# A change to a kernel

A Trainium2 kernel in raw Bass. Each change is traced through the code before it is run; then its result is given, and at the end why.

## The inputs

From the reference program:

~~~python
D_MODEL = 1024
BATCH = 1
SEQ = 256
DEPTH = 2
CHUNK = 64
GDN_HEADS = 4
GDN_DK = 128
GDN_DV = 128
CONV_WIDTH = 4
SWA_HEADS = 8
SWA_KV_HEADS = 2
SWA_DH = 64
SWA_WINDOW = 128
SWA_ROT_DIM = SWA_DH // 4
ROPE_THETA = 500000.0
RET_HEADS = 4
RET_DK = 256
RET_DV = 512
RET_THETA = 10000.0
FFN_DENSE = 2816
N_EXPERTS = 8
TOP_K = 2
FFN_EXPERT = 3584
ALPHA = (2.0 * DEPTH) ** 0.25
BETA = (8.0 * DEPTH) ** -0.25
LN_EPS = 1e-5
NORM_EPS = 1e-6
MASK_VALUE = -1e30
A_QK = GDN_HEADS * GDN_DK
A_V = GDN_HEADS * GDN_DV
B_Q = SWA_HEADS * SWA_DH
B_KV = SWA_KV_HEADS * SWA_DH
EVEN_WIDTHS = (2 * A_QK + A_V, A_V, GDN_HEADS, GDN_HEADS, B_Q, B_KV, B_KV)
EVEN_PROJ = 2 * A_QK + 2 * A_V + 2 * GDN_HEADS + B_Q + 2 * B_KV
D_MIX_EVEN = A_V + B_Q
RET_QK = RET_HEADS * RET_DK
RET_V = RET_HEADS * RET_DV
ODD_WIDTHS = (RET_QK, RET_QK, RET_V, RET_V)
ODD_PROJ = 2 * RET_QK + 2 * RET_V
kernel_name = "hybrid_gdn_swa_retention_moe_block"
~~~

The reference program's inputs, by name, type and shape:

~~~text
x: float32 [1, 256, 1024]
c: float32 [1, 1024]
positions: int32 [1, 256]
cond_w: float32 [2, 1024, 6144]
cond_b: float32 [2, 6144]
ln_w: float32 [2, 2, 1024]
ln_b: float32 [2, 2, 1024]
ev_w_in: float32 [1, 1024, 2824]
ev_conv_w: float32 [1, 4, 1536]
ev_a_log: float32 [1, 4]
ev_dt_bias: float32 [1, 4]
ev_gdn_norm_w: float32 [1, 128]
ev_sinks: float32 [1, 8]
ev_w_out: float32 [1, 1024, 1024]
ffn_w_up: float32 [1, 1024, 5632]
ffn_w_down: float32 [1, 2816, 1024]
od_w_in: float32 [1, 1024, 6144]
od_gn_w: float32 [1, 2048]
od_w_out: float32 [1, 2048, 1024]
moe_w_router: float32 [1, 1024, 8]
moe_b_router: float32 [1, 8]
moe_w_up: float32 [1, 8, 1024, 7168]
moe_w_down: float32 [1, 8, 3584, 1024]
~~~

## The kernel

This version passes the check below. Parts that the changes do not touch are left out, as marked.

~~~python
from contextlib import ExitStack
import numpy as np
import concourse.bass as bass
from concourse import mybir
ALU = mybir.AluOpType
ACT = mybir.ActivationFunctionType
AX = mybir.AxisListType
F32 = mybir.dt.float32
F32R = mybir.dt.float32r
I32 = mybir.dt.int32
P = 128
D = 1024
SEQ = 256
NT = SEQ // P
KC = D // P
CHUNK = 64
GH, GD = 4, 128
NTH = NT * GH
CONV_W = 4
QKV = 3 * GH * GD
# ... lines 21 to 23 left out
SROT = SD // 8
RH, RK, RV = 4, 256, 512
FFN = 2816
NE = 8
FFE = 3584
UNIT = 4096
RING = 3
PIECE = UNIT // 2
PART = UNIT // 4
BUFS = 3
ARENA = 25344
# ... lines 35 to 45 left out
NFREQ = RK // 2 + SROT
# ... lines 47 to 78 left out
    at, count, turn = {}, [0] * 8, 0
    def use(*key):
        nonlocal turn
        at[key] = (turn % 8, count[turn % 8])
# ... lines 83 to 89 left out
DOWN_COND = {0: 5, 2: 6, 3: 7}
OD_COND = {0: 8, 1: 9, 2: 10, 3: 11}
# ... lines 92 to 110 left out
def pe_order():
# ... lines 112 to 132 left out
    o += [("hT", 1, i) for i in (2, 3, 0, 1)]
    o += [("ev_out", u, t) for u in range(2) for t in range(NT)]
    o += [("hT", 2, i) for i in range(4)]
# ... lines 136 to 156 stand in the diff
    return o
N_UP = FFE // 256
N_DOWN = FFE // P // 4
N_UNITS = N_UP + N_DOWN
MAX_OVER = 2 * SEQ // (P + 1)
N_ITEMS = NE + MAX_OVER
def item_plan():
    at, count = {}, [0] * 8
    def use(bank, *key):
        at[key] = (bank, count[bank])
# ... lines 167 to 181 left out
class Steps:
    def __init__(self, eng, sem):
        self.eng, self.sem, self.n, self.base = eng, sem, 0, None
    def do(self, ins):
        ins.then_inc(self.sem, 1)
        self.n += 1
        return self.n
    def wait(self, n=None):
        n = self.n if n is None else n
        self.eng.wait_ge(self.sem, n if self.base is None else self.base + n)
    def then(self, ins):
        self.do(ins)
        self.wait()
SEMS = (
    "consts_in x_in c_in convw_in abw_in gates_in sinks_in bias_in gdnw_in ln_in gnw_in ret_in router_in late_in "
    "c_act pads_zero angle_ready trig_ready cond_acc h_ready gate_in gate_exp conv_done q_act k_act v_act squared "
# ... lines 198 to 204 stand in the diff
          ev_gdn_norm_w, ev_sinks, ev_w_out, ffn_w_up, ffn_w_down, od_w_in, od_gn_w, od_w_out,
          moe_w_router, moe_b_router, moe_w_up, moe_w_down, consts, out):
# ... lines 207 to 212 left out
    with ExitStack() as ctx:
        def sb(name, shape, dt=F32):
            return ctx.enter_context(nc.sbuf_tensor(name, shape, dt))
        S = {n: ctx.enter_context(nc.semaphore(n)) for n in SEMS}
# ... lines 217 to 220 left out
        ring = sb("ring", [P, RING * UNIT])
        xs = sb("xs", [P, NT, D])
        hs = sb("hs", [P, NT, D])
        mod = sb("mod", [P, 6 * D])
# ... lines 225 to 231 left out
        ident, ones = cpart["ident"], cpart["ones"]
# ... lines 233 to 235 left out
        def overlay(at, *specs):
            made = []
            with ExitStack() as place:
                if at:
                    place.enter_context(nc.sbuf_tensor(f"before_{specs[0][0]}", [P, at], F32))
                for name, shape, dt in specs:
                    made.append(place.enter_context(nc.sbuf_tensor(name, shape, dt)))
            return made
        W_AT, LO_AT, OWN_AT, TRIG_AT = 2 * D, 2 * D + 2 * BUFS * PART, 4 * D + 2 * BUFS * PART, ARENA - 2 * NT * NFREQ
        hT_hi, w_part, hT_lo = overlay(0, ("hT_hi", [P, KC, SEQ], F32R), ("w_part", [P, BUFS, 2, PART], F32R),
# ... lines 246 to 254 stand in the diff
            at = [0]
            def take(*dims):
# ... lines 257 to 266 left out
        def over_all(a, n):
            return a.unsqueeze(1).broadcast_to([P, n, a.shape[-1]])
# ... lines 269 to 286 left out
        X, Y = th(norm[:, 0:1024]), th(norm[:, 1024:2048])
# ... lines 288 to 305 left out
        sin_t, cos_t = trig[:, 0], trig[:, 1]
# ... lines 307 to 311 left out
        ab_w = tiny(KC, 8)
        gdnw = tiny(P)
        bias_rows = tiny(P)
        cT, eps_n, eps_ln = tiny(KC), tiny(1), tiny(1)
# ... lines 316 to 320 left out
        stats, aggr, rstd = tiny(NT, 2, 6), tiny(NT, 2), tiny(NT)
# ... lines 322 to 325 left out
        ret_d, gnw, r_qk, r_qT = low(RH, 2 * P), low(2, RV), low(NT, 2, RK), low(4, SEQ)
        r_s, r_y = low(3 * P), low(NT, RV)
        r_v = hs[:, :, :].rearrange("p t n -> p (t n)").rearrange("p (a t n) -> p a t n", a=2, t=NT)
        r_g = ln[:, :, :].rearrange("p t n -> p (t n)").rearrange("p (a t n) -> p a t n", a=2, t=NT)
        masks = carver(cst[:, 2 * P:])
        r_tmp = [masks(2, P) for _ in range(4)]
# ... lines 332 to 334 left out
        p_tok, pw_tok = er(NT, P), er(NT, P)
        pwT = mod[:, 4096:4096 + SEQ].rearrange("p (t s) -> p t s", t=NT)
        ye = acc
        ysum = arena[:, 0:W_AT].rearrange("p (t n) -> p t n", t=NT)
        strict, iota = mt(P), mt(P)
        late = mod[:, 0:2 * P]
        rw, rb = mt(KC, NE), mt(NE)
        logit, eq1, eq2, key_, l2 = (mt(NT, NE) for _ in range(5))
        m1, m2, i1, i2, e12, w1, w2 = (mt(NT) for _ in range(7))
        table, pick = mt(6, 2 * NE), mt(6, 2 * NE)
        picked, code, hot, item_no, cnt, over, rank_o = (mt(6), mt(2 * NE), mt(2 * NE), mt(1), mt(NE), mt(NE), mt(NE))
        over_hot, over_id = mt(3, NE), mt(3)
        TWO_PARTS = ("ffn_up", "od_qk")
        units, landed, last_in, before = {}, [0] * RING, [None] * RING, {}
# ... lines 349 to 405 left out
        def to_fill(pe, *key):
            b, n = fills[key]
            if n:
                pe.wait_ge(bank_free[b], n)
            return banks[b], bank_full[b]
        def filled(eng, *key):
            b, n = fills[key]
            eng.wait_ge(bank_full[b], n + 1)
            return banks[b], bank_free[b]
        def taken(eng, *key):
            b, n = fills[key]
            eng.wait_ge(bank_free[b], n + 1)
# ... lines 418 to 428 left out
        def slot_landed(eng, it, a):
            slot, n = a % RING, a // RING
            eng.wait_ge(weights_in[slot], it * (32 * SLOT_USES) + (landed[slot] + 32 * n + 32))
            return ring[:, slot * UNIT:(slot + 1) * UNIT]
        def split(eng, sem, it, n):
            eng.wait_ge(S[sem], it * (2 * N_UNITS) + ({"w_hi": N_PARTS, "w_lo": n_low["w_lo"]}[sem] + n))
# ... lines 435 to 528 left out
        def _(pe):
# ... lines 530 to 538 left out
            def cond(l, u):
                i = cond_n[0]
                cond_n[0] += 1
                bank, full = to_fill(pe, "cond", l, u)
                pe.wait_ge(S["cond_acc"], i + 1)
                mm(bank[:], ones, acc[:, i % 2], start=True, stop=True).then_inc(full, 1)
            def three(bank, lhs, rhs, start, stop):
                mm(bank, lhs[0], rhs[1], start=start, stop=False)
                mm(bank, lhs[1], rhs[0], start=False, stop=False)
                return mm(bank, lhs[0], rhs[0], start=False, stop=stop)
# ... lines 549 to 559 left out
            def part(*key):
                sem, count = low_mark[key]
                pe.wait_ge(S[sem], count)
                return [part_buffer(key, i) for i in range(2)]
            def project(key, stage, n=512):
                for j in range(4):
                    w = part(*key, j)
                    if j == 0:
                        outs = [to_fill(pe, *key, t) for t in range(NT)]
                    for t in range(NT):
                        taken(pe, "hT", stage, j // 2 * 2 + t)
                        bank, full = outs[t]
                        for k in range(2):
                            kk = 2 * j + k
                            last = three(bank[:, 0:n], [a[:, kk, t * P:(t + 1) * P] for a in (hT_hi, hT_lo)],
                                         [a[:, k] for a in w], kk == 0, kk == KC - 1)
                        if j == 3:
# ... lines 577 to 597 stand in the diff
                    w = part("ev_in", u, j)
# ... lines 599 to 605 left out
                    if j < 3:
                        last.then_inc(S["piece_used"], 1)
# ... lines 608 to 756 left out
            turn(1, lambda half, t: taken(pe, "pv", t) if half else pe.wait_ge(S["mix_ready"], t + 1), (2, 3, 0, 1))
# ... lines 758 to 766 stand in the diff
                        ch = 4 * i + j
# ... lines 768 to 772 left out
                        if j < parts - 1:
# ... lines 774 to 781 stand in the diff
                bank, full = to_fill(pe, "ffn_T", u)
                for j in range(2):
                    for t in range(NT):
                        last = nc.tensor.transpose(bank[:, (2 * j + t) * P:(2 * j + t + 1) * P],
                                                   ff_a[:, u % 2, t, j * P:(j + 1) * P], ident)
                last.then_inc(full, 1)
            for u in range(FFN // 256):
                project(("ffn_up", u), 2)
                if u - 1 in UP_COND:
# ... lines 791 to 852 stand in the diff
            bank, full = to_fill(pe, "rank")
            mask = [table[:, 2 + t, 0:NE] for t in range(NT)]
# ... lines 855 to 858 left out
            mm(bank[:, 2 * NE:3 * NE], ones, mask[1], start=False, stop=True).then_inc(full, 1)
            def gather(fill):
# ... lines 861 to 939 left out
        def _(act):
# ... lines 941 to 952 left out
            def cond(l, u):
                if l == 1:
                    if u < 10:
                        act.wait_ge(S["h_ready"], 8)
                    else:
                        act.wait_ge(S["ln_done"], 4)
                bank, free = filled(act, "cond", l, u)
                scale = 1.0 if u // 2 in (1, 4) else 0.0
                f(mod[:, 512 * u:512 * u + 512], bank[:], ACT.Copy, bias=scale).then_inc(free, 1)
            def copy(key, to, view=None, func=ACT.Copy, scale=1.0):
                bank, free = filled(act, *key)
                src = bank[:] if view is None else view(bank)
                f(to, src, func, scale=scale).then_inc(free, 1)
            def turned(stage, order=(0, 1, 2, 3)):
                for i in order:
                    half, t = i // 2, i % 2
                    bank, _ = filled(act, "hT", stage, i)
                    f(hT_hi[:, 4 * half:4 * half + 4, t * P:(t + 1) * P], bank[:].rearrange("p (k s) -> p k s", k=4),
                      ACT.Copy).then_inc(S["turn_hi"], 1)
            at = [0]
            def split_to(end):
                for key in split_order[at[0]:end]:
                    n = part_no[key]
                    if n >= BUFS:
                        part_read(act, split_order[n - BUFS])
                    f(part_buffer(key, 0), slot_part(act, key), ACT.Copy).then_inc(S["w_hi"], 1)
                at[0] = max(at[0], end)
            def split_ahead(*key):
                split_to(parts_ahead(key))
            heads = lambda b: b[:].rearrange("p (h j) -> p h j", h=GH)
# ... lines 983 to 988 stand in the diff
            split_to(BUFS)
# ... lines 990 to 1064 left out
            def deviations(var_ready, done, first, eps):
                for t in range(NT):
                    act.wait_ge(S[var_ready], first + t + 1)
                    f(rstd[:, t:t + 1], aggr[:, t, 1:2], ACT.Sqrt, bias=eps).then_inc(S[done], 1)
# ... lines 1069 to 1074 left out
            def ffn_turned(u):
                bank, _ = filled(act, "ffn_T", u)
                f(ffT_hi[:, 2 * u:2 * u + 2], bank[:].rearrange("p (j s) -> p j s", j=2), ACT.Copy) \
                    .then_inc(S["rows_hi"], 1)
            for u in range(FFN // 256):
                split_ahead("ffn_up", u)
                for t in range(NT):
                    if u >= 2:
                        taken(act, "ffn_up", u - 2, t)
                    bank, _ = filled(act, "ffn_up", u, t)
                    f(ff_s[:, u % 2, t], bank[:, 0:256], ACT.Silu).then_inc(S["ffn_silu"], 1)
                if u - 1 in UP_COND:
# ... lines 1087 to 1125 stand in the diff
            f(e12, e12, ACT.Exp).then_inc(S["route_exp"], 1)
            for half in range(2):
                bank, _ = filled(act, "gather", half)
                f(heT_hi[:, 4 * half:4 * half + 4], heads(bank), ACT.Copy).then_inc(S["tok_hi"], 1)
            def item(it, late=0):
                def take(key, to, view, func=ACT.Copy):
                    bank, free = item_filled(act, it, *key)
                    f(to, view(bank), func).then_inc(free, 1)
# ... lines 1134 to 1143 left out
                for u in range(N_UNITS):
                    if 1 <= u <= N_UP:
                        item_taken(act, it, "up", (u - 3) % N_UP, ago=int(u < 3))
                        bank, _ = item_filled(act, it, "up", u - 1)
                        f(e_s[:, (u - 1) % 2], bank[:, 0:256], ACT.Silu).then_inc(S["e_silu"], 1)
# ... lines 1149 to 1152 left out
                    if 1 <= u <= N_UP:
                        bank, _ = item_filled(act, it, "act_T", u - 1)
                        f(eT_hi[:, 2 * u - 2:2 * u], bank[:, 0:256].rearrange("p (j s) -> p j s", j=2),
                          ACT.Copy).then_inc(S["act_hi"], 1)
                    if u == N_UP + 1:
                        for half in range(2):
                            bank, _ = item_filled(act, it, "gather", half)
# ... lines 1160 to 1168 stand in the diff
            deviations("resid_var", "resid_rstd", 3 * NT, eps_ln)
        @block.vector
        def _(dve):
            V = Steps(dve, S["dve_step"])
            tt, ts, stt = nc.vector.tensor_tensor, nc.vector.tensor_scalar, nc.vector.scalar_tensor_tensor
            quad = lambda a, t: a[:, GH * t:GH * t + GH]
            heads = lambda b: b[:].rearrange("p (h j) -> p h j", h=GH)
# ... lines 1176 to 1229 left out
            def turned(stage, order=(0, 1, 2, 3)):
                for n, i in enumerate(order):
# ... lines 1232 to 1234 left out
                    to = (slice(None), slice(4 * half, 4 * half + 4), slice(t * P, (t + 1) * P))
                    tt(hT_lo[to], bank[:].rearrange("p (k s) -> p k s", k=4), hT_hi[to].bitcast(F32),
                       ALU.subtract).then_inc(free, 1)
            at = [0]
            def split_to(end):
                for key in split_order[at[0]:end]:
                    if low_mark[key][0] != "w_lo":
                        continue
                    dve.wait_ge(S["w_hi"], part_no[key] + 1)
                    tt(part_buffer(key, 1), slot_part(dve, key), part_buffer(key, 0).bitcast(F32),
                       ALU.subtract).then_inc(S["w_lo"], 1)
# ... lines 1246 to 1251 stand in the diff
                bank, free = filled(dve, *key)
                dve.wait_ge(S["rows_hi"], rows_n[0])
                hi, lo = to
                tt(lo, view(bank), hi.bitcast(F32), ALU.subtract).then_inc(free, 1)
# ... lines 1256 to 1268 left out
            def layer_norm(stage):
# ... lines 1270 to 1273 left out
                for t in range(NT):
                    V.wait()
                    nc.vector.bn_aggr(aggr[:, t], stats[:, t]).then_inc(S["resid_var"], 1)
                dve.wait_ge(S["ln_in"], 32 * (stage + 1))
                for t in range(NT):
                    dve.wait_ge(S["resid_rstd"], NT * stage + t + 1)
                    V.then(nc.vector.reciprocal(rstd[:, t:t + 1], rstd[:, t:t + 1]))
                    V.then(ts(hs[:, t], hs[:, t], aggr[:, t, 0:1], rstd[:, t:t + 1], ALU.subtract, ALU.mult))
# ... lines 1282 to 1287 stand in the diff
            modulate(0, 0)
            turned(0)
# ... lines 1290 to 1484 left out
            def ffn_turned(u):
                rows_turned(("ffn_T", u), [a[:, 2 * u:2 * u + 2] for a in (ffT_hi, ffT_lo)],
                            lambda b: b[:].rearrange("p (j s) -> p j s", j=2))
            for u in range(FFN // 256):
# ... lines 1489 to 1494 left out
                    tt(ff_a[:, u % 2, t], ff_s[:, u % 2, t], bank[:, 256:512], ALU.mult).then_inc(free, 1)
                if u in UP_COND:
# ... lines 1497 to 1505 stand in the diff
                for half in range(2):
                    residual(0, 5, ("ffn_down", t, half), t, half)
# ... lines 1508 to 1567 stand in the diff
            taken(dve, "router")
            iota8 = over_all(iota[:, 0:NE], NT)
# ... lines 1570 to 1577 left out
            tt(e12, m2, m1, ALU.subtract).then_inc(S["route_in"], 1)
# ... lines 1579 to 1592 left out
            V.do(nc.vector.tensor_copy(table[:, 0:2, 0:NE], places))
# ... lines 1594 to 1606 stand in the diff
                V.then(ts(over_hot[:, i], code[:, NE:], float(NE + i), None, ALU.is_equal))
                V.do(tt(over_hot[:, i], over_hot[:, i], iota[:, 0:NE], ALU.mult))
            V.wait()
# ... lines 1610 to 1642 stand in the diff
                    bank, free = item_filled(dve, it, "back", i)
                    to = ysum[:, i // 2, 512 * (i % 2):512 * (i % 2) + 512]
                    tt(to, to, bank[:], ALU.add).then_inc(free, 1)
            def item(it, late=0):
# ... lines 1647 to 1651 left out
                for u in range(N_UNITS):
# ... lines 1653 to 1664 left out
                    if 1 <= u <= N_UP:
                        dve.wait_ge(S["act_hi"], it * N_UP + u)
                        bank, free = item_filled(dve, it, "act_T", u - 1)
                        to = slice(2 * u - 2, 2 * u)
                        tt(eT_lo[:, to], bank[:, 0:256].rearrange("p (j s) -> p j s", j=2),
                           eT_hi[:, to].bitcast(F32), ALU.subtract).then_inc(free, 1)
# ... lines 1671 to 1685 stand in the diff
            add_back(dve.value_load(over_int[0:1, 3:4], min_val=0, max_val=MAX_OVER) + NE)
# ... lines 1687 to 1693 left out
        def _(pool):
# ... lines 1695 to 1721 left out
            def split_to(*key):
                end = parts_ahead(key)
                for k in split_order[at[0]:end]:
                    if low_mark[k][0] == "w_lo_pool":
                        pool.wait_ge(S["w_hi"], part_no[k] + 1)
                        tt(part_buffer(k, 1), slot_part(pool, k), part_buffer(k, 0).bitcast(F32),
                           ALU.subtract).then_inc(S["w_lo_pool"], 1)
                at[0] = end
# ... lines 1730 to 1750 left out
            for h in range(RH):
                pool.wait_ge(S["gnw_in"], 16 * min(h + 2, RH))
                split_to("od_g", h)
                for t in range(NT):
                    taken(pool, "od_g", h, t)
                    tt(r_g[:, h % 2, t], r_g[:, h % 2, t], gnw[:, h % 2], ALU.mult).then_inc(S["od_gate"], 1)
                if h + 2 < RH:
                    pool.wait_ge(S["od_gate"], NT * h + NT)
                    load_gnw(h + 2)
                if h == 0:
                    pool.wait_ge(S["h_ready"], 12)
# ... lines 1762 to 1773 stand in the diff
def kernel(**inputs):
# ... lines 1775 to 1785 left out
~~~

## The check

Each version is built for the chip and then run in the instruction-level simulator with its race detector on. The run must end, and the outputs must be finite and agree with the reference within bounds. A version can fail by a data race, a semaphore race, a deadlock, NaN or inf, wrong values, a read of memory that it has not written, or a refusal by the build. The simulator fills memory that was never written with NaN and refuses most reads of bytes that still belong to an earlier tile.

## Change 1, to the kernel above

~~~diff
--- before.py
+++ after.py
@@ -136,21 +136,18 @@
     for u in range(FFN // 256):
         o += [("ffn_up", u, t) for t in range(NT)] + ([("cond", 1, UP_COND[u - 1])] if u - 1 in UP_COND else [])
         o += [("ffn_T", u - 1)] if u else []
-    o += [("ffn_T", FFN // 256 - 1)]
-    o += [("ffn_down", t, h) for t in range(NT) for h in range(2)] + [("cond", 1, u) for u in DOWN_COND.values()]
+    o += [("ffn_down", t, h) for t in range(NT) for h in range(2)] + [("ffn_T", FFN // 256 - 1)] + [("cond", 1, u) for u in DOWN_COND.values()]
     o += [("hT", 3, i) for i in range(4)]
-    for h in range(RH + 1):
-        if h < RH:
-            o += [("od_qk", h, t) for t in range(NT)]
+    for h in range(RH):
+        o += [("od_qk", h, t) for t in range(NT)]
         if h:
-            o += [("cond", 1, OD_COND[h - 1])]
-            o += [("ret_y", h - 1, t) for t in range(NT)]
-        if h < RH:
-            o += [("od_v", h, t) for t in range(NT)] + [("ret_T", h, t) for t in range(NT)]
-            o += [("od_g", h, t) for t in range(NT)] + [("ret_s", h)]
+            o += [("cond", 1, OD_COND[h - 1])] + [("ret_y", h - 1, t) for t in range(NT)]
+        o += [("od_v", h, t) for t in range(NT)] + [("ret_T", h, t) for t in range(NT)]
+        o += [("od_g", h, t) for t in range(NT)] + [("ret_s", h)]
         if h:
             o += [("ret_yT", h - 1, t) for t in range(NT)]
-    o += [("od_out", t, h) for t in range(NT) for h in range(2)]
+    o += [("cond", 1, OD_COND[RH - 1])] + [("od_out", t, i) for t in range(NT) for i in range(2)]
+    o += [("ret_y", RH - 1, t) for t in range(NT)] + [("ret_yT", RH - 1, t) for t in range(NT)]
     o += [("hT", 4, i) for i in range(4)]
     o += [("router",), ("rank",)]
     o += [("gather", 0), ("gather", 1)]
@@ -198,7 +195,7 @@
     "qk_norm rope_done k_raw g_rhs b_rhs exp_row dec_exp e_col q_dec level_mask y0_ready score_sub sink_sub "
     "prob_exp sink_exp v_first ssq_ready o_rstd z_w mix_ready resid_var resid_rstd ln_done ffn_silu down_units "
     "od_rope od_gate ret_var ret_rstd ret_y route_in route_exp rank_in over_ready p_ready e_silu w_hi w_lo w_lo_pool "
-    "turn_hi rows_hi piece_used act_hi tok_hi back_zero out_done "
+    "turn_hi rows_hi nw_hi nw_lo zeroed piece_used act_hi tok_hi back_zero out_done "
     "dve_step last_step"
 ).split()
 def trunk(nc, x, c, positions, cond_w, cond_b, ln_w, ln_b, ev_w_in, ev_conv_w, ev_a_log, ev_dt_bias,
@@ -246,9 +243,10 @@
                                        ("hT_lo", [P, KC, SEQ], F32R))
         ffT_hi, ffT_lo = overlay(OWN_AT, ("ffT_hi", [P, FFN // P, SEQ], F32R), ("ffT_lo", [P, FFN // P, SEQ], F32R))
         yT_hi, yT_lo = overlay(OWN_AT, ("yT_hi", [P, RH * RV // P, SEQ], F32R), ("yT_lo", [P, RH * RV // P, SEQ], F32R))
-        w_hi, w_lo, eT_hi, eT_lo, heT_hi, heT_lo = overlay(
-            W_AT, *((n, [P, 3, PIECE], F32R) for n in ("w_hi", "w_lo")),
-            *((n, [P, FFE // P, P], F32R) for n in ("eT_hi", "eT_lo")), *((n, [P, KC, P], F32R) for n in ("heT_hi", "heT_lo")))
+        w_hi, eT_hi, w_lo, eT_lo, heT_hi, heT_lo = overlay(
+            W_AT, *((n + i, [P, *dims], F32R) for i in ("_hi", "_lo") for n, dims in (("w", (3, PIECE)), ("eT", (FFE // P, P)))),
+            *((n, [P, KC, P], F32R) for n in ("heT_hi", "heT_lo")))
+        nw_hi, nw_lo = overlay(TRIG_AT - 2 * KC * NE, *((n, [P, KC, NE], F32R) for n in ("nw_hi", "nw_lo")))
         MOE_AT = W_AT + 6 * PIECE + 2 * FFE + 2 * D
         arena = sb("arena", [P, ARENA])
         def carver(region):
@@ -577,21 +575,20 @@
                             last.then_inc(full, 1)
                     if j < 3:
                         last.then_inc(S["piece_used"], 1)
-            def narrow(region, t, w, start=True, stop=True):
+            def narrow(region, t):
                 for k in range(KC):
-                    for a in (hT_lo, hT_hi):
-                        last = mm(region, a[:, k, t * P:(t + 1) * P].bitcast(F32), w[:, k],
-                                  start=(k == 0 and a is hT_lo), stop=(k == KC - 1 and a is hT_hi))
+                    last = three(region, [a[:, k, t * P:(t + 1) * P] for a in (hT_hi, hT_lo)],
+                                 (nw_hi[:, k], nw_lo[:, k]), k == 0, k == KC - 1)
                 return last
             for u in FIRST_COND:
                 cond(0, u)
             turn(0, h_ready(0))
-            pe.wait_ge(S["abw_in"], 16)
+            pe.wait_ge(S["nw_lo"], 1)
             for t in range(NT):
                 for half in range(2):
                     taken(pe, "hT", 0, 2 * half + t)
                 bank, full = to_fill(pe, "ab", t)
-                narrow(bank[:, 0:8], t, ab_w).then_inc(full, 1)
+                narrow(bank[:, 0:8], t).then_inc(full, 1)
             for u, c_ in ((0, 4), (1, 5), (2, None)):
                 outs = [to_fill(pe, "ev_in", u, i) for i in range(4)]
                 for j in range(4):
@@ -758,9 +755,10 @@
             project(("ev_out", 0), 1)
             project(("ev_out", 1), 1)
             turn(2, h_ready(1))
-            def down(kind, lhs, n_units, n_chunks):
+            def down(kind, lhs, n_units, n_chunks, between):
                 outs = {(t, h): to_fill(pe, kind, t, h) for t in range(NT) for h in range(2)}
                 for i in range(n_units):
+                    between(i)
                     parts = unit_parts((kind, i))
                     for j in range(parts):
                         w = part(kind, i, j)
@@ -774,8 +772,6 @@
                             last.then_inc(S["piece_used"], 1)
                         elif i < n_units - 1:
                             last.then_inc(S["down_units"], 1)
-                    if kind == "ffn_down" and i - 1 in DOWN_COND:
-                        cond(1, DOWN_COND[i - 1])
             def ffn_turn(u):
                 for t in range(NT):
                     taken(pe, "ffn_up", u, t)
@@ -791,62 +787,71 @@
                     cond(1, UP_COND[u - 1])
                 if u:
                     ffn_turn(u - 1)
-            ffn_turn(FFN // 256 - 1)
-            for u in range(FFN // 256):
-                taken(pe, "ffn_T", u)
-            down("ffn_down", (ffT_hi, ffT_lo), 6, FFN // P)
+            def ffn_between(i):
+                if i == 1:
+                    ffn_turn(FFN // 256 - 1)
+                if i > 1 and i - 2 in DOWN_COND:
+                    cond(1, DOWN_COND[i - 2])
+                taken(pe, "ffn_T", min(2 * i + 1, FFN // 256 - 1))
+            down("ffn_down", (ffT_hi, ffT_lo), 6, FFN // P, ffn_between)
             turn(3, h_ready(2))
-            for h in range(RH + 1):
-                if h < RH:
-                    project(("od_qk", h), 3)
+            def weighted_values(g):
+                taken(pe, "ret_s", g)
+                for t in range(NT):
+                    taken(pe, "od_v", g, t)
+                for t in range(NT):
+                    bank, full = to_fill(pe, "ret_y", g, t)
+                    for j in range(t + 1):
+                        b0 = (0, P, 2 * P)[t + j]
+                        last = mm(bank[:], r_s[:, b0:b0 + P], r_v[:, g % 2, j], start=(j == 0), stop=(j == t))
+                    last.then_inc(full, 1)
+            def turn_rows(g):
+                for t in range(NT):
+                    pe.wait_ge(S["ret_y"], 2 * g + t + 1)
+                    bank, full = to_fill(pe, "ret_yT", g, t)
+                    for a in range(4):
+                        last = nc.tensor.transpose(bank[:, a * P:(a + 1) * P], r_y[:, t, a * P:(a + 1) * P], ident)
+                    last.then_inc(full, 1)
+            for h in range(RH):
+                project(("od_qk", h), 3)
                 if h:
                     cond(1, OD_COND[h - 1])
-                    g = h - 1
-                    taken(pe, "ret_s", g)
-                    for t in range(NT):
-                        taken(pe, "od_v", g, t)
-                    for t in range(NT):
-                        bank, full = to_fill(pe, "ret_y", g, t)
-                        for j in range(t + 1):
-                            b0 = (0, P, 2 * P)[t + j]
-                            last = mm(bank[:], r_s[:, b0:b0 + P], r_v[:, g % 2, j], start=(j == 0), stop=(j == t))
-                        last.then_inc(full, 1)
-                if h < RH:
-                    project(("od_v", h), 3)
-                    for t in range(NT):
-                        pe.wait_ge(S["od_rope"], 2 * h + t + 1)
-                        bank, full = to_fill(pe, "ret_T", h, t)
-                        for a in range(4):
-                            last = nc.tensor.transpose(bank[:, a * P:(a + 1) * P],
-                                                       r_qk[:, t, a // 2, (a % 2) * P:(a % 2 + 1) * P], ident)
-                        last.then_inc(full, 1)
-                    project(("od_g", h), 3)
-                    for t in range(NT):
-                        taken(pe, "ret_T", h, t)
-                    bank, full = to_fill(pe, "ret_s", h)
-                    for j, q0 in ((0, 0), (1, P)):
-                        for a in range(2):
-                            last = mm(bank[:, j * SEQ:j * SEQ + SEQ - q0], r_qT[:, 2 + a, j * P:(j + 1) * P],
-                                      r_qT[:, a, q0:SEQ], start=(a == 0), stop=(a == 1))
+                    weighted_values(h - 1)
+                project(("od_v", h), 3)
+                for t in range(NT):
+                    pe.wait_ge(S["od_rope"], 2 * h + t + 1)
+                    bank, full = to_fill(pe, "ret_T", h, t)
+                    for a in range(4):
+                        last = nc.tensor.transpose(bank[:, a * P:(a + 1) * P],
+                                                   r_qk[:, t, a // 2, (a % 2) * P:(a % 2 + 1) * P], ident)
                     last.then_inc(full, 1)
+                project(("od_g", h), 3)
+                for t in range(NT):
+                    taken(pe, "ret_T", h, t)
+                bank, full = to_fill(pe, "ret_s", h)
+                for j, q0 in ((0, 0), (1, P)):
+                    for a in range(2):
+                        last = mm(bank[:, j * SEQ:j * SEQ + SEQ - q0], r_qT[:, 2 + a, j * P:(j + 1) * P],
+                                  r_qT[:, a, q0:SEQ], start=(a == 0), stop=(a == 1))
+                last.then_inc(full, 1)
                 if h:
-                    for t in range(NT):
-                        pe.wait_ge(S["ret_y"], 2 * g + t + 1)
-                        bank, full = to_fill(pe, "ret_yT", g, t)
-                        for a in range(4):
-                            last = nc.tensor.transpose(bank[:, a * P:(a + 1) * P], r_y[:, t, a * P:(a + 1) * P], ident)
-                        last.then_inc(full, 1)
-            for h in range(RH):
-                for t in range(NT):
-                    taken(pe, "ret_yT", h, t)
-            down("od_out", (yT_hi, yT_lo), 4, RH * RV // P)
+                    turn_rows(h - 1)
+            cond(1, OD_COND[RH - 1])
+            def od_between(i):
+                if i == 1:
+                    weighted_values(RH - 1)
+                if i == 2:
+                    turn_rows(RH - 1)
+                for t in range(NT):
+                    taken(pe, "ret_yT", i, t)
+            down("od_out", (yT_hi, yT_lo), 4, RH * RV // P, od_between)
             turn(4, h_ready(3))
-            pe.wait_ge(S["router_in"], 32)
+            pe.wait_ge(S["nw_lo"], 2)
             for i in range(4):
                 taken(pe, "hT", 4, i)
             bank, full = to_fill(pe, "router")
             for t in range(NT):
-                last = narrow(bank[:, t * NE:(t + 1) * NE], t, rw)
+                last = narrow(bank[:, t * NE:(t + 1) * NE], t)
             last.then_inc(full, 1)
             pe.wait_ge(S["late_in"], 16)
             pe.wait_ge(S["rank_in"], 1)
@@ -983,6 +988,8 @@
             for i in range(2):
                 act.wait_ge(S["angle_ready"], i + 1)
                 f(trig[:, i], ang[i], ACT.Sin).then_inc(S["trig_ready"], 1)
+            act.wait_ge(S["abw_in"], 16)
+            f(nw_hi[:], ab_w, ACT.Copy).then_inc(S["nw_hi"], 1)
             for u in FIRST_COND:
                 cond(0, u)
             turned(0)
@@ -1087,39 +1094,50 @@
                     cond(1, UP_COND[u - 1])
                 if u:
                     ffn_turned(u - 1)
-            ffn_turned(FFN // 256 - 1)
             for i in range(6):
+                if i > 1 and i - 2 in DOWN_COND:
+                    cond(1, DOWN_COND[i - 2])
                 split_ahead("ffn_down", i)
-                if i - 1 in DOWN_COND:
-                    cond(1, DOWN_COND[i - 1])
+                if i == 0:
+                    ffn_turned(FFN // 256 - 1)
             deviations("resid_var", "resid_rstd", NT, eps_ln)
             turned(3)
-            for h in range(RH + 1):
-                if h < RH:
-                    split_ahead("od_qk", h)
+            def turned_rows(g):
+                for t in range(NT):
+                    bank, _ = filled(act, "ret_yT", g, t)
+                    f(yT_hi[:, 4 * g:4 * g + 4, t * P:(t + 1) * P], heads(bank), ACT.Copy).then_inc(S["rows_hi"], 1)
+            for h in range(RH):
+                split_ahead("od_qk", h)
                 if h:
                     cond(1, OD_COND[h - 1])
                     deviations("ret_var", "ret_rstd", NT * (h - 1), eps_n)
-                if h < RH:
-                    split_ahead("od_v", h)
-                    for t in range(NT):
-                        if h >= 2:
-                            filled(act, "ret_y", h - 2, NT - 1)
-                        copy(("od_v", h, t), r_v[:, h % 2, t])
-                    for t in range(NT):
-                        copy(("ret_T", h, t), r_qT[:, :, t * P:(t + 1) * P], heads)
-                    split_ahead("od_g", h)
-                    for t in range(NT):
-                        if h >= 2:
-                            act.wait_ge(S["ret_y"], 2 * (h - 2) + NT)
-                        copy(("od_g", h, t), r_g[:, h % 2, t], func=ACT.Silu)
+                split_ahead("od_v", h)
+                for t in range(NT):
+                    if h >= 2:
+                        filled(act, "ret_y", h - 2, NT - 1)
+                    copy(("od_v", h, t), r_v[:, h % 2, t])
+                for t in range(NT):
+                    copy(("ret_T", h, t), r_qT[:, :, t * P:(t + 1) * P], heads)
+                split_ahead("od_g", h)
+                for t in range(NT):
+                    if h >= 2:
+                        act.wait_ge(S["ret_y"], 2 * (h - 2) + NT)
+                    copy(("od_g", h, t), r_g[:, h % 2, t], func=ACT.Silu)
                 if h:
-                    for t in range(NT):
-                        bank, _ = filled(act, "ret_yT", h - 1, t)
-                        f(yT_hi[:, 4 * (h - 1):4 * h, t * P:(t + 1) * P], heads(bank), ACT.Copy) \
-                            .then_inc(S["rows_hi"], 1)
+                    turned_rows(h - 1)
+            cond(1, OD_COND[RH - 1])
             for i in range(4):
                 split_ahead("od_out", i)
+                if i == 0:
+                    deviations("ret_var", "ret_rstd", NT * (RH - 1), eps_n)
+                if i == 1:
+                    turned_rows(RH - 1)
+            act.wait_ge(S["router_in"], 32)
+            f(nw_hi[:], rw, ACT.Copy).then_inc(S["nw_hi"], 1)
+            filled(act, "od_out", 1, 1)
+            w = slot_landed(act, 0, 0)
+            for half in range(2):
+                f(w_hi[:, half], w[:, half * PIECE:(half + 1) * PIECE], ACT.Copy).then_inc(S["w_hi"], 1)
             deviations("resid_var", "resid_rstd", 2 * NT, eps_ln)
             turned(4)
             act.wait_ge(S["route_in"], 1)
@@ -1160,9 +1178,6 @@
                             f(heT_hi[:, 4 * half:4 * half + 4], heads(bank), ACT.Copy).then_inc(S["tok_hi"], 1)
                 for h in range(2):
                     take(("down", h), ye[:, h], lambda b: b[:])
-            w = slot_landed(act, 0, 0)
-            for half in range(2):
-                f(w_hi[:, half], w[:, half * PIECE:(half + 1) * PIECE], ACT.Copy).then_inc(S["w_hi"], 1)
             with act.Fori(0, NE) as it:
                 item(it)
             over_loop(act, lambda it: item(it, 1))
@@ -1246,6 +1261,10 @@
                 at[0] = max(at[0], end)
             def split_ahead(*key):
                 split_to(parts_ahead(key))
+            def rest(it, n, slot, buf):
+                split(dve, "w_hi", it, n + 1)
+                at = ring[:, slot * UNIT + (n % 2) * PIECE:slot * UNIT + (n % 2 + 1) * PIECE]
+                tt(w_lo[:, buf], at, w_hi[:, buf].bitcast(F32), ALU.subtract).then_inc(S["w_lo"], 1)
             rows_n = [0]
             def rows_turned(key, to, view):
                 rows_n[0] += 1
@@ -1282,6 +1301,10 @@
                     V.then(tt(hs[:, t], hs[:, t], ln[:, 0], ALU.mult))
                     tt(xs[:, t], hs[:, t], ln[:, 1], ALU.add).then_inc(S["ln_done"], 1)
                 dve.wait_ge(S["ln_done"], NT * stage + NT)
+            def narrow_lo(w, n):
+                dve.wait_ge(S["nw_hi"], n)
+                tt(nw_lo[:], w, nw_hi[:].bitcast(F32), ALU.subtract).then_inc(S["nw_lo"], 1)
+            narrow_lo(ab_w, 1)
             for u in FIRST_COND:
                 cond(0, u)
             dve.wait_ge(S["x_in"], 16)
@@ -1497,9 +1520,10 @@
                     cond(1, UP_COND[u])
                 if u:
                     ffn_turned(u - 1)
-            ffn_turned(FFN // 256 - 1)
             for i in range(6):
                 split_ahead("ffn_down", i)
+                if i == 0:
+                    ffn_turned(FFN // 256 - 1)
                 if i in DOWN_COND:
                     cond(1, DOWN_COND[i])
             for t in range(NT):
@@ -1508,60 +1532,70 @@
             layer_norm(1)
             modulate(1, 0)
             turned(3)
-            for h in range(RH + 1):
-                if h < RH:
-                    split_ahead("od_qk", h)
-                    for t in range(NT):
-                        bank, free = filled(dve, "od_qk", h, t)
-                        x1, x2 = (bank[:].rearrange("p (a n) -> p a n", a=2)[:, :, i * P:(i + 1) * P] for i in range(2))
-                        tabs = [over_all(a[:, t, 0:P], 2) for a in (cos_t, sin_t)]
-                        if NT * h + t:
-                            dve.wait_ge(S["od_rope"], NT * h + t)
-                        V.do(tt(r_tmp[0], x1, tabs[0], ALU.mult))
-                        V.do(tt(r_tmp[1], x2, tabs[1], ALU.mult))
-                        V.do(tt(r_tmp[2], x2, tabs[0], ALU.mult))
-                        tt(r_tmp[3], x1, tabs[1], ALU.mult).then_inc(free, 1)
-                        taken(dve, "od_qk", h, t)
-                        if h:
-                            filled(dve, "ret_T", h - 1, t)
-                        V.do(tt(r_qk[:, t, :, 0:P], r_tmp[0], r_tmp[1], ALU.subtract))
-                        tt(r_qk[:, t, :, P:2 * P], r_tmp[2], r_tmp[3], ALU.add).then_inc(S["od_rope"], 1)
+            def rotate(h):
+                for t in range(NT):
+                    bank, free = filled(dve, "od_qk", h, t)
+                    x1, x2 = (bank[:].rearrange("p (a n) -> p a n", a=2)[:, :, i * P:(i + 1) * P] for i in range(2))
+                    tabs = [over_all(a[:, t, 0:P], 2) for a in (cos_t, sin_t)]
+                    if NT * h + t:
+                        dve.wait_ge(S["od_rope"], NT * h + t)
+                    V.do(tt(r_tmp[0], x1, tabs[0], ALU.mult))
+                    V.do(tt(r_tmp[1], x2, tabs[1], ALU.mult))
+                    V.do(tt(r_tmp[2], x2, tabs[0], ALU.mult))
+                    tt(r_tmp[3], x1, tabs[1], ALU.mult).then_inc(free, 1)
+                    taken(dve, "od_qk", h, t)
+                    if h:
+                        filled(dve, "ret_T", h - 1, t)
+                    V.do(tt(r_qk[:, t, :, 0:P], r_tmp[0], r_tmp[1], ALU.subtract))
+                    tt(r_qk[:, t, :, P:2 * P], r_tmp[2], r_tmp[3], ALU.add).then_inc(S["od_rope"], 1)
+            def head_norm(g):
+                for t in range(NT):
+                    bank, _ = filled(dve, "ret_y", g, t)
+                    V.then(nc.vector.bn_stats(stats[:, t, 0], bank[:]))
+                    nc.vector.bn_aggr(aggr[:, t], stats[:, t, 0]).then_inc(S["ret_var"], 1)
+                for t in range(NT):
+                    dve.wait_ge(S["ret_rstd"], NT * g + t + 1)
+                    V.then(nc.vector.reciprocal(rstd[:, t:t + 1], rstd[:, t:t + 1]))
+                    if g:
+                        filled(dve, "ret_yT", g - 1, t)
+                    bank, free = filled(dve, "ret_y", g, t)
+                    ts(r_y[:, t], bank[:], aggr[:, t, 0:1], rstd[:, t:t + 1], ALU.subtract, ALU.mult).then_inc(free, 1)
+                    taken(dve, "ret_y", g, t)
+                    dve.wait_ge(S["od_gate"], NT * g + t + 1)
+                    tt(r_y[:, t], r_y[:, t], r_g[:, g % 2, t], ALU.mult).then_inc(S["ret_y"], 1)
+            def turned_rows(g):
+                for t in range(NT):
+                    to = (slice(None), slice(4 * g, 4 * g + 4), slice(t * P, (t + 1) * P))
+                    rows_turned(("ret_yT", g, t), (yT_hi[to], yT_lo[to]), heads)
+            dve.wait_ge(S["ret_in"], 16)
+            for h in range(RH):
+                split_ahead("od_qk", h)
+                rotate(h)
                 if h:
-                    g = h - 1
-                    for t in range(NT):
-                        bank, _ = filled(dve, "ret_y", g, t)
-                        V.then(nc.vector.bn_stats(stats[:, t, 0], bank[:]))
-                        nc.vector.bn_aggr(aggr[:, t], stats[:, t, 0]).then_inc(S["ret_var"], 1)
-                    for t in range(NT):
-                        dve.wait_ge(S["ret_rstd"], NT * g + t + 1)
-                        V.then(nc.vector.reciprocal(rstd[:, t:t + 1], rstd[:, t:t + 1]))
-                        if g:
-                            filled(dve, "ret_yT", g - 1, t)
-                        bank, free = filled(dve, "ret_y", g, t)
-                        ts(r_y[:, t], bank[:], aggr[:, t, 0:1], rstd[:, t:t + 1], ALU.subtract, ALU.mult).then_inc(free, 1)
-                        taken(dve, "ret_y", g, t)
-                        dve.wait_ge(S["od_gate"], NT * g + t + 1)
-                        tt(r_y[:, t], r_y[:, t], r_g[:, g % 2, t], ALU.mult).then_inc(S["ret_y"], 1)
-                if h < RH:
-                    split_ahead("od_v", h)
-                    split_ahead("od_g", h)
-                    cond(1, OD_COND[h])
-                    dve.wait_ge(S["ret_in"], 16)
-                    bank, free = filled(dve, "ret_s", h)
-                    V.do(tt(r_s[:, 0:2 * P], bank[:, 0:2 * P], ret_d[:, h], ALU.mult))
-                    tt(r_s[:, 2 * P:3 * P], bank[:, 2 * P:3 * P], ret_d[:, h, 0:P], ALU.mult).then_inc(free, 1)
+                    head_norm(h - 1)
+                split_ahead("od_v", h)
+                split_ahead("od_g", h)
+                cond(1, OD_COND[h])
+                bank, free = filled(dve, "ret_s", h)
+                V.do(tt(r_s[:, 0:2 * P], bank[:, 0:2 * P], ret_d[:, h], ALU.mult))
+                tt(r_s[:, 2 * P:3 * P], bank[:, 2 * P:3 * P], ret_d[:, h, 0:P], ALU.mult).then_inc(free, 1)
                 if h:
-                    for t in range(NT):
-                        to = (slice(None), slice(4 * (h - 1), 4 * h), slice(t * P, (t + 1) * P))
-                        rows_turned(("ret_yT", h - 1, t), (yT_hi[to], yT_lo[to]), heads)
+                    turned_rows(h - 1)
             for i in range(4):
                 split_ahead("od_out", i)
+                if i == 0:
+                    head_norm(RH - 1)
+                if i == 1:
+                    turned_rows(RH - 1)
             for t in range(NT):
                 for half in range(2):
                     residual(1, 2, ("od_out", t, half), t, half)
             layer_norm(2)
             modulate(1, 3)
+            narrow_lo(rw, 2)
             turned(4)
+            for n in range(2):
+                rest(0, n, 0, n)
             dve.wait_ge(S["late_in"], 16)
             bank, free = filled(dve, "router")
             tt(logit, bank[:, 0:NT * NE].rearrange("p (t e) -> p t e", t=NT), over_all(rb, NT), ALU.add).then_inc(free, 1)
@@ -1594,13 +1628,37 @@
             V.do(ts(table[:, 0:2, NE:], places, -float(P), None, ALU.add))
             nc.vector.tensor_copy(cnt, bank[:, NT * NE:NT * NE + NE]).then_inc(free, 1)
             taken(dve, "rank")
+            V.do(nc.vector.memset(item_no, 0.0))
+            V.do(nc.vector.tensor_copy(code[:, 0:NE], iota[:, 0:NE]))
+            V.then(nc.vector.memset(code[:, NE:], -1.0))
+            def build():
+                V.then(ts(hot, code, item_no, None, ALU.is_equal))
+                V.do(ts(item_no, item_no, 1.0, None, ALU.add))
+                V.then(tt(pick, table, over_all(hot, 6), ALU.mult))
+                V.then(nc.vector.tensor_reduce(picked, pick, AX.X, ALU.add))
+                for t in range(NT):
+                    V.do(ts(p_tok[:, t], iota, picked[:, t:t + 1], picked[:, 2 + t:3 + t], ALU.is_equal, ALU.mult))
+                for t in range(NT):
+                    last = ts(pw_tok[:, t], iota, picked[:, t:t + 1], picked[:, 4 + t:5 + t], ALU.is_equal, ALU.mult)
+                    if t < NT - 1:
+                        V.do(last)
+                last.then_inc(S["p_ready"], 1)
+            def tokens_lo(half, bank_free_, count):
+                bank, free = bank_free_
+                dve.wait_ge(S["tok_hi"], count)
+                to = slice(4 * half, 4 * half + 4)
+                tt(heT_lo[:, to], heads(bank), heT_hi[:, to].bitcast(F32), ALU.subtract).then_inc(free, 1)
+            BUILD_STEPS = 7
+            n0 = V.n
+            build()
+            assert V.n - n0 == BUILD_STEPS
+            V.wait()
             V.then(ts(over, cnt, float(P), None, ALU.is_gt))
             src, dst = over, rank_o
             for d in (1, 2, 4):
                 V.do(nc.vector.tensor_copy(dst[:, 0:d], src[:, 0:d]))
                 V.then(tt(dst[:, d:], src[:, d:], src[:, 0:NE - d], ALU.add))
                 src, dst = dst, (cnt if dst is rank_o else rank_o)
-            V.do(nc.vector.tensor_copy(code[:, 0:NE], iota[:, 0:NE]))
             V.then(stt(code[:, NE:], src, float(NE), over, ALU.add, ALU.mult))
             V.then(ts(code[:, NE:], code[:, NE:], -1.0, None, ALU.add))
             for i in range(MAX_OVER):
@@ -1610,33 +1668,9 @@
             V.do(nc.vector.tensor_copy(over_int[0:1, 3:4], src[0:1, NE - 1:NE]))
             V.then(nc.vector.tensor_reduce(over_id, over_hot, AX.X, ALU.add))
             nc.vector.tensor_copy(over_int[0:1, 0:3], over_id[0:1, :]).then_inc(S["over_ready"], 1)
-            V.do(nc.vector.memset(item_no, 0.0))
-            for t in range(NT):
-                V.do(nc.vector.memset(ysum[:, t], 0.0))
-            nc.vector.memset(pwT, 0.0).then_inc(S["back_zero"], 1)
-            nc.vector.memset(ye[:], 0.0).then_inc(S["back_zero"], 1)
-            V.wait()
-            def build():
-                V.then(ts(hot, code, item_no, None, ALU.is_equal))
-                V.do(ts(item_no, item_no, 1.0, None, ALU.add))
-                V.then(tt(pick, table, over_all(hot, 6), ALU.mult))
-                V.then(nc.vector.tensor_reduce(picked, pick, AX.X, ALU.add))
-                for t in range(NT):
-                    V.do(ts(p_tok[:, t], iota, picked[:, t:t + 1], picked[:, 2 + t:3 + t], ALU.is_equal, ALU.mult))
-                for t in range(NT):
-                    last = ts(pw_tok[:, t], iota, picked[:, t:t + 1], picked[:, 4 + t:5 + t], ALU.is_equal, ALU.mult)
-                    if t < NT - 1:
-                        V.do(last)
-                last.then_inc(S["p_ready"], 1)
-            BUILD_STEPS = 7
-            n0 = V.n
-            build()
-            assert V.n - n0 == BUILD_STEPS
+            for half in range(2):
+                tokens_lo(half, filled(dve, "gather", half), 1 + half)
             steps_before = V.n
-            def rest(it, n, slot, buf):
-                split(dve, "w_hi", it, n + 1)
-                at = ring[:, slot * UNIT + (n % 2) * PIECE:slot * UNIT + (n % 2 + 1) * PIECE]
-                tt(w_lo[:, buf], at, w_hi[:, buf].bitcast(F32), ALU.subtract).then_inc(S["w_lo"], 1)
             def add_back(it):
                 for i in range(4):
                     item_taken(dve, it, "back", i, ago=1)
@@ -1671,15 +1705,7 @@
                     if u == N_UP + 1:
                         for half in range(2):
                             tokens_lo(half, item_filled(dve, it, "gather", half), it * 2 + (3 + half))
-            def tokens_lo(half, bank_free_, count):
-                bank, free = bank_free_
-                dve.wait_ge(S["tok_hi"], count)
-                to = slice(4 * half, 4 * half + 4)
-                tt(heT_lo[:, to], heads(bank), heT_hi[:, to].bitcast(F32), ALU.subtract).then_inc(free, 1)
-            for half in range(2):
-                tokens_lo(half, filled(dve, "gather", half), 1 + half)
-            for n in range(2):
-                rest(0, n, 0, n)
+            dve.wait_ge(S["zeroed"], NT)
             with dve.Fori(0, NE) as it:
                 item(it)
             over_loop(dve, lambda it: item(it, 1))
@@ -1762,12 +1788,18 @@
                     pool.dma_start(late, consts[:, N_FIRST:N_FIRST + 2 * P]).then_inc(S["late_in"], 16)
                     pool.dma_start(rw, moe_w_router[0].rearrange("(k p) e -> p k e", p=P)).then_inc(S["router_in"], 16)
                     pool.dma_start(rb, moe_b_router.broadcast_to([P, NE])).then_inc(S["router_in"], 16)
-            split_to("od_out", 0)
+            split_to("od_out", 1)
             pool.wait_ge(S["ret_y"], 2 * RH)
             load_ln(2)
             split_to("od_out", 3)
             pool.wait_ge(S["ln_done"], 3 * NT)
             load_ln(3)
+            nc.gpsimd.memset(pwT, 0.0).then_inc(S["back_zero"], 1)
+            filled(pool, "hT", 4, 3)
+            nc.gpsimd.memset(ye[:], 0.0).then_inc(S["back_zero"], 1)
+            filled(pool, "router")
+            for t in range(NT):
+                nc.gpsimd.memset(ysum[:, t], 0.0).then_inc(S["zeroed"], 1)
 _INS = ["x", "c", "positions", "cond_w", "cond_b", "ln_w", "ln_b", "ev_w_in", "ev_conv_w", "ev_a_log", "ev_dt_bias",
         "ev_gdn_norm_w", "ev_sinks", "ev_w_out", "ffn_w_up", "ffn_w_down", "od_w_in", "od_gn_w", "od_w_out",
         "moe_w_router", "moe_b_router", "moe_w_up", "moe_w_down"]
~~~

### Trace

1. Hunks in order.
 - `pe_order`: the last `ffn_T` moves after `ffn_down`. The tail of the retention loop becomes cond 11, four `od_out`, two `ret_y`, two `ret_yT`.
 - `SEMS`: adds `nw_hi`, `nw_lo`, `zeroed`.
 - Overlays: `w_hi, eT_hi, w_lo, eT_lo, heT_*` are reordered, and `nw_hi/nw_lo` are added below `TRIG_AT`.
 - PE: `narrow` uses split operands, `down` takes `between`, the head loop is unrolled at its end, and the router waits for `nw_lo` at 2.
 - ACT: writes `nw_hi` twice, defers head 3, and splits the first MoE unit earlier.
 - DVE: adds `narrow_lo`, defers head 3, moves `rest`, `build` and `tokens_lo` earlier, drops the memsets, and waits for `zeroed`.
 - Pool: `split_to("od_out", 1)`, then memsets of `pwT`, `ye` and `ysum`.

2. Does the fill order still match PE in the FFN tail? `down` calls `to_fill` for four `ffn_down` keys first, then `ffn_turn(10)` at i=1, then conds 5, 6, 7 at i=2, 4, 5. The list has 4+1+3 = 8 fills, so all eight banks differ and no open accumulator is reused. The following `hT 3` fills take the four `ffn_down` banks, after the residual frees them. It matches.

3. Are the `ffT` chunks ready? Unit i reads chunks 4i to 4i+3, and `ffn_T` u supplies 2u and 2u+1. The wait is on `min(2 * i + 1, 10)`: i=0 gives 1, i=2 gives 5, i=5 gives 10 (chunks 20, 21). Even u is no longer waited for by name. The frees come from DVE, whose queue the Trainium skill's TensorE page calls strict FIFO, and the free for u=2i+1 comes from an instruction later than that for u=2i. `r_s` is published the same way: a `V.do` half, then a half that increments `free`. No fault is found.

4. Can the FFN tail deadlock? PE unit 0 needs the four `ffn_down` banks free, `ffn_T` 1 and its split parts, not `ffn_T` 10. ACT and DVE run `split_ahead("ffn_down", 0)` before `ffn_turned(10)`, which PE feeds after unit 0. ACT's cond 5 at i=2 follows its split of unit 1, and PE issues that cond after unit 1. DVE has computed the partial sums by i=0. `parts_ahead` is not printed; provided it covers the named unit, as its uses require, no cycle is visible.

5. The retention tail. Going backward from cond 11 the fills are ret_yT(2) two, ret_s, od_g two, ret_T two, od_v(3,1). So cond takes od_v's bank, `od_out` takes those of ret_T and od_g, `ret_y(3)` those of ret_s and ret_yT(2,0), and `ret_yT(3)` those of ret_yT(2,1) and cond. No `od_out` accumulator bank is touched while open.
 PE runs unit 0, `weighted_values(3)`, unit 1, `turn_rows(3)`, unit 2, then unit 3 after `ret_yT(3)`. DVE runs `head_norm(3)` after splitting unit 0 and `turned_rows(3)` after unit 1. ACT mirrors it with `deviations` and `turned_rows`. Pool's `ret_y` wait of 8 is met by `head_norm(3)`. There is no cycle in the printed lines.

6. The new narrow operands. NFREQ = 128+8 = 136, so `TRIG_AT` = 25344-544 = 24800 and `nw` covers 24672 to 24800. `ffT` ends at 10240+11264 = 21504 and `yT` at 18432. The MoE matrices end at 23552, so only small scratch can overlap. Some carvers are left out, so the full occupancy is not settled.
 Writers: ACT waits for `abw_in` or `router_in`, writes `nw_hi` and increments; DVE waits for `nw_hi` n, writes `nw_lo`; PE waits for `nw_lo` 1 and 2. The second `nw_hi` write follows PE's first use by a long chain. `three` receives hi and lo pairs in F32R on both sides. The second `start` in the router bank comes after region t=0 is finished, so clearing the bank's bits costs nothing.

7. The moved first MoE split. `w_hi` covers 2048 to 8192, exactly the old `w_part`. ACT writes it after `filled(act, "od_out", 1, 1)`, so PE has read every part. `hT_lo` at 8192 to 10240 survives until `eT_hi` is written later. `w_lo` at 11776 to 17920 overlaps `yT`, dead by then.

8. DVE's earlier `build`. `item_no`, the first half of `code` and the -1 half are written and waited for by `V.then`. `build` has 1+1+1+1+2+1 = 7 steps. The following `V.wait()` precedes rewriting `code`. The assertion holds.

9. Pool's memsets. `ysum` is `arena[:, 0:W_AT]`, the bytes of `hT_hi`. `filled(pool, "router")` follows all PE reads of it, and DVE waits for `zeroed` at NT. `ye = acc` waits for `hT 4,3`, which PE produces after `h_ready(3)`. Both are covered as far as the lines show.

10. `pwT = mod[:, 4096:4096 + SEQ]` is cleared before either of those waits. Who still uses these bytes? ACT's cond writes `mod[:, 512 * u:...]` with bias 1.0 for `u // 2 in (1, 4)`, so columns 4096 to 5119 (u=8, 9) are the scale of the second modulation. DVE runs `layer_norm(2)`, then `modulate(1, 3)`, which takes chunks 3 and 4. The body of `modulate` is left out, but ACT's guard confirms the lifetime: for u below 10 it waits for `h_ready` 8, that is for both layer 0 modulations, before overwriting those chunks.

11. Is Pool ordered after that read? Its sequence is `pool.wait_ge(S["ln_done"], 3 * NT)`, `load_ln(3)`, `memset(pwT)`. `ln_done` reaches 6 at the last `xs` write of `layer_norm(2)`, before `modulate(1, 3)` starts. `load_ln` is unprinted, but its callers place the wait in front of it, and its stated purpose needs only `ln_done`. The following `filled(pool, "hT", 4, 3)` would order Pool after modulation, but it stands after this memset. The former DVE memset ran after `taken(dve, "rank")`, in DVE order behind `modulate`; that order is gone.

12. The effect: Pool and DVE both start from `ln_done` = 6, one writing `mod[4096:4352]` and the other reading it as scale. The engines are independent processors and, as the Trainium skill's architecture page states, unsynchronized access to the same memory is a hazard. Zeros could also reach the first 256 scale columns and give wrong values, but the detector should meet the unordered pair first.

13. Forecast: the bank order, deferred head and narrow split appear to hold. The unordered `pwT` clear against `modulate(1, 3)` ranks first, since no schedule supplies the missing edge. The remaining doubt is the unprinted `load_ln` and `modulate`. A data race is expected.

Verdict before the run: it fails with a data race (chance of passing: 13 in 100).

### Result

The version failed with a data race.

~~~text
RaceCondition: Single-core race (core 0)
WRITE(mod) without proper synchronization with prior op READ(mod) which is DVE instruction #851, but this WRITE is only synchronized with DVE instructions through #849.
Prior Instruction I-9642 : DVE TensorTensor out=[dt.float32@hs_set+1024:[[2048, 128], [1, 512]]] in=[dt.float32@xs_set+1024:[[2048, 128], [1, 512]], dt.float32@mod_set+4096:[[6144, 128], [1, 512]]] op=AluOpType.mult  update:S[dve_step]++1
Current Instruction I-10863 :  PL Memset out=[dt.float32@mod_set+4096:[[6144, 128], [1, 256]]] mode=Const constant=0  update:S[back_zero]++1
~~~

## Trying a fix

Steps 10 to 12 already found it. Pool's Memset I-10863 writes `mod[4096:4352]`, the bytes of `pwT`; DVE #851, I-9642, reads 512 scale columns from 4096 in `modulate(1, 3)`, while Pool is ordered only after #849, likely through `ln_done`.

~~~diff
--- before.py
+++ after.py
@@ -1795,6 +1795,6 @@
             pool.wait_ge(S["ln_done"], 3 * NT)
             load_ln(3)
+            filled(pool, "hT", 4, 3)
             nc.gpsimd.memset(pwT, 0.0).then_inc(S["back_zero"], 1)
-            filled(pool, "hT", 4, 3)
             nc.gpsimd.memset(ye[:], 0.0).then_inc(S["back_zero"], 1)
             filled(pool, "router")
~~~

The last `hT` fill of stage 4 comes from PE after `h_ready(3)`, which likely covers every modulation read, so the `pwT` clear then follows them. The two `back_zero` increments keep their order and total, and that fill needs neither, so no cycle appears. The remaining risk is a second fault behind this one, in the moved scratch or the new `nw_hi` and `nw_lo` bytes, whose carvers are partly unprinted. Chance of passing: 77 in 100.

The patched version passed the check.

The pass confirms that `filled(pool, "hT", 4, 3)` in front of the `pwT` clear is enough in the simulator; the patched version was not run on a chip. It cures the fault and gives up only the overlap of this clear with the modulation and the turn behind it. The forecast guessed what `h_ready(3)` and the left-out carvers cover. The narrow operands and the deferred head passed with the rest, not alone.

## Why change 1 failed

Engines run in parallel, and only semaphores order them; this is from the Trainium skill's architecture page. A wait on `ln_done` covers DVE up to the increments that it counts, and nothing that DVE does later.

Before the change the clear stood in DVE's own stream, behind `modulate` and `taken(dve, "rank")`. A chip has the same missing edge: Pool's zeros could replace the scale before DVE reads it and give wrong values, depending on timing (not run).

The trace in hindsight. Steps 10 and 11 decided it, and both hold. Step 11 also saw that the later `filled(pool, "hT", 4, 3)` would have ordered Pool, which is the repair. Step 3 is wrong in one clause: u = 10 is even, and `down` waits for it by name at i = 5. This does not touch the fault.

The message settles the doubt over the unprinted `modulate`: it does read column 4096 as a factor. Steps 4, 6, 10 and 11 leaned on the left-out `parts_ahead`, carvers, `load_ln` and `modulate`. The pass of the patched version agrees in the simulator with what steps 2 to 9 found, and no second fault showed.

To carry over. When a memset moves to another engine, find the last reader of the bytes it aliases, and check that the wait standing before it follows that read and not merely an earlier step of the reader's engine.
